# A change to a kernel

A Trainium2 kernel in Tile. Each change is traced through the code before it is run; then its result is given, and at the end why.

## The inputs

From the reference program:

~~~python
D_MODEL = 1024
BATCH = 1
SEQ = 1024
DEPTH = 1
DEC_BATCH = 1
DEC_SEQ = 256
PAST_LEN = 128
F32 = jnp.float32
N_MIXERS = 4
EXPAND = 2
E_WIDTH = EXPAND * D_MODEL
NORM_EPS = 1e-6
CHUNK = 64
HG_DK = 128
HG_HEADS = E_WIDTH // HG_DK
HG_DV = E_WIDTH // HG_HEADS
HY_EMB = 33
HY_BANDS = (HY_EMB - 1) // 2
HY_FH = 64
HY_INNER = 2
HY_SHORT = 3
HY_FAST_DECAY = 0.3
HY_SLOW_DECAY = 1.5
HY_TARGET = 1e-2
HY_FILTER_SCALE = 0.05
RT_HEADS = 4
RT_QK = D_MODEL
RT_DK = RT_QK // RT_HEADS
RT_DV = E_WIDTH // RT_HEADS
RT_ROPE_BASE = 10000.0
LRU_CONV = 4
LRU_BLOCKS = 16
LRU_BS = E_WIDTH // LRU_BLOCKS
LRU_C = 8.0
N_HG = len(range(0, DEPTH, N_MIXERS))
N_HY = len(range(1, DEPTH, N_MIXERS))
N_RT = len(range(2, DEPTH, N_MIXERS))
N_LRU = len(range(3, DEPTH, N_MIXERS))
kernel_name = 'hybrid_bidir_interleaved_encoder'
~~~

The reference program's inputs, by name, type and shape:

~~~text
x_prompt: float32 [1, 1024, 1024]
x_sample: float32 [1, 256, 1024]
c_prompt: float32 [1, 1024]
c_sample: float32 [1, 1024]
ada_w: float32 [1, 1024, 3072]
ada_b: float32 [1, 3072]
norm_g: float32 [1, 1024]
final_g: float32 [1024]
hg_lb: float32 [2, 2048]
hg_w_in: float32 [1, 1024, 10240]
hg_norm_g: float32 [1, 128]
hg_w_out: float32 [1, 2048, 1024]
hy_w_in: float32 [0, 1024, 8192]
hy_b_in: float32 [0, 8192]
hy_conv_w: float32 [0, 3, 6144]
hy_conv_b: float32 [0, 6144]
hy_f_w1: float32 [0, 33, 64]
hy_f_b1: float32 [0, 64]
hy_f_w2: float32 [0, 2, 64, 64]
hy_f_b2: float32 [0, 2, 64]
hy_f_wout: float32 [0, 64, 4096]
hy_f_freq: float32 [0, 64]
hy_skip: float32 [0, 2048]
hy_w_out: float32 [0, 2048, 1024]
rt_w_in: float32 [0, 1024, 6144]
rt_gn_g: float32 [0, 2048]
rt_w_out: float32 [0, 2048, 1024]
lru_w_in: float32 [0, 1024, 4096]
lru_conv_w: float32 [0, 4, 2048]
lru_conv_b: float32 [0, 2048]
lru_gate_w: float32 [0, 2, 2, 16, 128, 128]
lru_gate_b: float32 [0, 2, 2, 2048]
lru_lambda: float32 [0, 2, 2048]
lru_w_out: float32 [0, 2048, 1024]
~~~

## The kernel

This version passes the check below.

~~~python
import itertools
from contextlib import ExitStack
import concourse.bass as bass
import concourse.tile as tile
from concourse import bass_utils, mybir
from concourse.masks import make_identity
from concourse._compat import with_exitstack
F32 = mybir.dt.float32
F32R = mybir.dt.float32r
U8 = mybir.dt.uint8
U32 = mybir.dt.uint32
AF = mybir.ActivationFunctionType
ALU = mybir.AluOpType
PE = mybir.EngineType.PE
PSUM = bass.MemoryType.PSUM
DRAM = bass.MemoryType.DRAM
P = 128
D = 1024
KT = D // P
E = 2048
NH = 16
TP = 1024
TS = 256
T = TP + TS
NT = T // P
C = 64
EPS = 1e-6
SEGS = ((0, 512), (512, 512), (1024, 256))
HP = 400
LAG = (1.6,1.6)
PACE = (1.2,1.2)
LAG_LAST = 3.0
PACE_LAST = 0.8
PACE_TAIL = 0.9
LEAD = 5
FIRST = (0, 8)
LAST = (7, 9)
@with_exitstack
def kernel_body(
    ctx: ExitStack,
    tc: tile.TileContext,
    x_prompt: bass.AP,
    x_sample: bass.AP,
    c_prompt: bass.AP,
    c_sample: bass.AP,
    ada_w: bass.AP,
    ada_b: bass.AP,
    norm_g: bass.AP,
    final_g: bass.AP,
    hg_lb: bass.AP,
    hg_w_in: bass.AP,
    hg_norm_g: bass.AP,
    hg_w_out: bass.AP,
    y_prompt: bass.AP,
    y_sample: bass.AP,
):
    nc = tc.nc
    pe, act, dve, pool, sp = nc.tensor, nc.scalar, nc.vector, nc.gpsimd, nc.sync
    w_in = hg_w_in[0].rearrange("(k p) n -> p k n", p=P)
    xs = [x_prompt[0, j * P:(j + 1) * P, :] for j in range(TP // P)] + \
         [x_sample[0, j * P:(j + 1) * P, :] for j in range(TS // P)]
    ys = [y_prompt[0, j * P:(j + 1) * P, :] for j in range(TP // P)] + \
         [y_sample[0, j * P:(j + 1) * P, :] for j in range(TS // P)]
    const = ctx.enter_context(tc.tile_pool(name="const", bufs=1))
    dram = ctx.enter_context(tc.tile_pool(name="dram", bufs=1, space=DRAM))
    ps = ctx.enter_context(tc.tile_pool(name="ps", bufs=1, space=PSUM))
    u_dram = dram.tile([P, NH - 1, T], F32, name="u_dram")
    u_last = dram.tile([P, 1, T], F32, name="u_last")
    gate_dram = dram.tile([2, D], F32, name="gate_dram")
    def pj_bank(name):
        return ps.tile([P, 512], F32, tag="pj", bufs=3, name=name)
    def tu_bank(name):
        return ps.tile([P, 512], F32, tag="tu", bufs=2, name=name)
    ident = const.tile([P, P], F32, name="ident")
    make_identity(nc, ident)
    eps_t = const.tile([P, 1], F32, name="eps_t")
    pool.memset(eps_t, EPS)
    ones_r = const.tile([P, P], F32R, name="ones_r")
    dve.memset(ones_r.bitcast(F32), 1.0 / P)
    lbT = const.tile([P, 2 * NH + 1], F32, name="lbT")
    f_scale = const.tile([P, NH], F32, name="f_scale")
    f_bias = const.tile([P, NH], F32, name="f_bias")
    k_bias = const.tile([P, NH], F32, name="k_bias")
    k_scale = const.tile([P, NH], F32, name="k_scale")
    ng_half = const.tile([P, 1], F32, name="ng_half")
    mod = const.tile([P, 2, KT, 2], F32, name="mod")
    csT = const.tile([P, KT, 2], F32, name="csT")
    wp = tc.alloc_tile_pool(name="wp", bufs=1, side="right")
    hpool = tc.alloc_tile_pool(name="hpool", bufs=1, side="right")
    h_hi = [hpool.tile([P, KT, sl], F32R, name=f"h_hi{i}") for i, (_, sl) in enumerate(SEGS)]
    h_lo = [hpool.tile([P, KT, sl], F32R, name=f"h_lo{i}") for i, (_, sl) in enumerate(SEGS)]
    def load_raw(src, name):
        raw = wp.tile([P, 1024], F32, tag="raw", bufs=2, name=f"{name}_r")
        a, b = src.shape[1], src.shape[2]
        sp.dma_start(raw.rearrange("p (a b) -> p a b", a=a), src)
        return raw, name, a
    def split_w(raw, name, a):
        hi = wp.tile([P, 1024], F32R, tag="whi", bufs=3, name=f"{name}_h")
        lo = wp.tile([P, 1024], F32R, tag="wlo", bufs=3, name=f"{name}_l")
        act.copy(hi, raw)
        pool.tensor_tensor(lo, raw, hi.bitcast(F32), ALU.subtract)
        return (hi.rearrange("p (a b) -> p a b", a=a), lo.rearrange("p (a b) -> p a b", a=a))
    order = []
    for e in range(NH):
        if e % 2 == 0:
            order += [("q", e), ("ff", e), ("v", e), ("fb", e), ("z", e)]
        else:
            order += [("ff", e), ("q", e), ("fb", e), ("z", e)]
    col = {"q": 0, "ff": E, "fb": 2 * E, "z": 4 * E}
    ready = {}
    def fetch_raw(i):
        kind, e = order[i]
        if kind == "v":
            return [load_raw(w_in[:, 4 * j:4 * j + 4, 3 * E + e * P:3 * E + (e + 2) * P], f"wv{e}_{j}")
                    for j in range(2)]
        c = col[kind] + e * P
        return load_raw(w_in[:, :, c:c + P], f"w{kind}{e}")
    def split(i, raw):
        ready[i] = [split_w(*r) for r in raw] if order[i][0] == "v" else split_w(*raw)
    def fetch(i):
        if i < len(order):
            split(i, fetch_raw(i))
    p0 = tc.alloc_tile_pool(name="p0", bufs=1)
    ada3 = ada_w[0].rearrange("(k p) n -> p k n", p=P)
    xT = [p0.tile([P, KT, sl], F32, name=f"xT{i}") for i, (_, sl) in enumerate(SEGS)]
    xts, p_acc, aws, raws, mrows = {}, {}, {}, {}, {}
    late_h = ((1, 0), (2, 0))
    def load_x(j):
        xts[j] = p0.tile([P, D], F32, tag="xj", bufs=4, name=f"xj{j}")
        sp.dma_start(xts[j], xs[j])
    def load_mod(r):
        for k0 in range(0, KT, 4):
            for i in range(2):
                aws[r, k0, i] = p0.tile([P, 4, 256], F32, tag="aw", bufs=7, name=f"aw{r}_{k0}_{i}")
                sp.dma_start(aws[r, k0, i], ada3[:, k0:k0 + 4, i * D + r * 256:i * D + (r + 1) * 256])
    def norm_x(j):
        xj = xts[j]
        sq = p0.tile([P, D], F32, tag="sq", bufs=1, name=f"sq{j}")
        ssum = p0.tile([P, 1], F32, tag="ssum", bufs=4, name=f"ssum{j}")
        rst = p0.tile([P, 1], F32, tag="rst", bufs=4, name=f"rst{j}")
        act.activation(sq, xj, AF.Square, accum_out=ssum)
        act.activation(rst, ssum, AF.Sqrt, bias=eps_t, scale=1.0 / D)
        dve.reciprocal(rst, rst)
        dve.tensor_scalar_mul(xj, xj, rst)
    def transpose_x(j):
        xj = xts[j]
        si = min(j // 4, 2)
        c = slice(j * P - SEGS[si][0], (j + 1) * P - SEGS[si][0])
        for h in range(2):
            xp = tu_bank(f"xp{j}_{h}")
            for i in range(4):
                k = 4 * h + i
                pe.transpose(xp[:, i * P:(i + 1) * P], xj[:, k * P:(k + 1) * P], ident)
            (act.copy if h and j % 4 else dve.tensor_copy)(
                xT[si][:, 4 * h:4 * h + 4, c], xp.rearrange("p (i c) -> p i c", i=4))
    def make_h(si, r):
        grp = 0 if SEGS[si][0] < TP else 1
        hv = [xT[si][:, k, :] for k in (2 * r, 2 * r + 1)]
        hi = [h_hi[si][:, k, :] for k in (2 * r, 2 * r + 1)]
        lo = [h_lo[si][:, k, :] for k in (2 * r, 2 * r + 1)]
        shift, scale = [[mod[:, s, k, grp:grp + 1] for k in (2 * r, 2 * r + 1)] for s in range(2)]
        act.activation(hv[0], hv[0], AF.Identity, bias=shift[0], scale=scale[0])
        dve.tensor_scalar(hv[1], hv[1], scale[1], shift[1], ALU.mult, ALU.add)
        dve.tensor_copy(hi[0], hv[0])
        act.copy(hi[1], hv[1])
        pool.tensor_tensor(lo[0], hv[0], hi[0].bitcast(F32), ALU.subtract)
        dve.tensor_tensor(lo[1], hv[1], hi[1].bitcast(F32), ALU.subtract)
    def mod_mm(r):
        acc = mod_ps[:, (r % 2) * 256:(r % 2) * 256 + P]
        for k in range(KT):
            for j in range(4):
                pe.matmul(acc[32 * j:32 * j + 2], csT[:, k, :],
                          aws[r, k // 4 * 4, j // 2][:, k % 4, (j % 2) * P:(j % 2 + 1) * P],
                          start=k == 0, stop=k == KT - 1)
        mrows[r] = p0.tile([P, P], F32, tag="mrow", bufs=2, name=f"mrow{r}")
        dve.tensor_copy(mrows[r], acc)
    def mod_tr(r):
        tr = mod_ps[:, (r % 2) * 256 + P:(r % 2 + 1) * 256]
        pe.transpose(tr, mrows[r], ident)
        i2 = slice(2 * r, 2 * r + 2)
        dst = mod[:, :, i2, :]
        dve.tensor_tensor(dst, tr.rearrange("p (s i r) -> p s i r", s=2, r=32)[:, :, :, 0:2],
                          abT[:, :2, i2].broadcast_to([P, 2, 2, 2]), ALU.add)
        dve.scalar_tensor_tensor(dst[:, 1], dst[:, 1], 1.0, abT[:, 2, i2].broadcast_to([P, 2, 2]),
                                 ALU.add, ALU.mult)
        for si in range(3):
            if (si, r) not in late_h:
                make_h(si, r)
    def first_project(r, accs):
        for i, si in accs:
            hi, lo = ready[i]
            for k in (2 * r, 2 * r + 1):
                for n, (a, h) in enumerate(((hi, h_hi), (hi, h_lo), (lo, h_hi))):
                    pe.matmul(p_acc[i, si], a[:, k, :], h[si][:, k, :],
                              start=k == n == 0, stop=k == KT - 1 and n == 2)
    with tc.manual_schedule():
        crow = p0.tile([2 * KT, P], F32, name="crow")
        sp.dma_start(crow[:KT], c_prompt.rearrange("o (k p) -> (o k) p", p=P))
        sp.dma_start(crow[KT:], c_sample.rearrange("o (k p) -> (o k) p", p=P))
        lbrow = p0.tile([2 * NH + 1, P], F32, name="lbrow")
        sp.dma_start(lbrow[:2 * NH], hg_lb.rearrange("l (h p) -> (l h) p", p=P))
        sp.dma_start(lbrow[2 * NH:], hg_norm_g)
        abn = p0.tile([24, P], F32, name="abn")
        sp.dma_start(abn[:16], ada_b[0, :2 * D].rearrange("(a p) -> a p", p=P))
        sp.dma_start(abn[16:], norm_g.rearrange("o (a p) -> (o a) p", p=P))
        for j in range(4):
            load_x(j)
        raws[0] = fetch_raw(0)
        load_mod(0)
        raws[1] = fetch_raw(1)
        lb_ps = tu_bank("lb_ps")
        pe.transpose(lb_ps[:, 96:112], crow, ident[:16, :16])
        act.activation(csT, lb_ps[:, 96:112].rearrange("p (c k) -> p k c", c=2), AF.Silu)
        pe.transpose(lb_ps[:, :2 * NH + 1], lbrow, ident[:2 * NH + 1, :2 * NH + 1])
        pe.transpose(lb_ps[:, 64:88], abn, ident[:24, :24])
        dve.tensor_copy(lbT, lb_ps[:, :2 * NH + 1])
        abT = p0.tile([P, 3, KT, 1], F32, name="abT")
        dve.tensor_copy(abT, lb_ps[:, 64:88].rearrange("p (s i o) -> p s i o", s=3, o=1))
        mod_ps = ps.tile([P, 512], F32, tag="ob", bufs=1, name="mod_ps")
        dve.memset(mod_ps, 0.0)
        def rows(j0, j1):
            norm_x(j0)
            for j in range(j0, j1):
                if j + 1 < j1:
                    norm_x(j + 1)
                transpose_x(j)
                if j + 4 < NT:
                    load_x(j + 4)
        rows(0, 4)
        for i in range(2):
            split(i, raws[i])
            p_acc[i, 0] = pj_bank(f"pf{i}_0")
            p_acc[i, 1] = ps.tile([P, 512], F32, tag="sc", bufs=2, name=f"pf{i}_1")
        mod_mm(0)
        load_mod(1)
        mod_tr(0)
        rows(4, 8)
        make_h(1, 0)
        first_project(0, ((0, 0), (1, 0)))
        rows(8, NT)
        make_h(2, 0)
        for i in range(2):
            p_acc[i, 2] = tu_bank(f"pf{i}_2")[:, :256]
        for r in range(1, 4):
            mod_mm(r)
            if r < 3:
                load_mod(r + 1)
            first_project(r - 1, ((0, 1),))
            mod_tr(r)
            first_project(r - 1, ((1, 1), (0, 2), (1, 2)))
            first_project(r, ((0, 0), (1, 0)))
        fetch(2)
        first_project(3, ((0, 1), (1, 1), (0, 2), (1, 2)))
        e0 = p0.tile([P, NH], F32, name="e0")
        e1 = p0.tile([P, NH], F32, name="e1")
        mx = p0.tile([P, NH], F32, name="mx")
        dve.tensor_tensor(mx, lbT[:, :NH], lbT[:, NH:2 * NH], ALU.max)
        dve.tensor_tensor(e0, lbT[:, :NH], mx, ALU.subtract)
        dve.tensor_tensor(e1, lbT[:, NH:2 * NH], mx, ALU.subtract)
        act.activation(e0, e0, AF.Exp)
        act.activation(e1, e1, AF.Exp)
        dve.tensor_tensor(e1, e1, e0, ALU.add)
        dve.reciprocal(e1, e1)
        dve.tensor_tensor(e0, e0, e1, ALU.mult)
        dve.tensor_scalar(f_scale, e0, -0.5, 0.5, ALU.mult, ALU.add)
        dve.tensor_tensor(f_bias, e0, f_scale, ALU.add)
        dve.tensor_scalar_mul(k_bias, f_scale, 0.5)
        dve.tensor_scalar_mul(k_scale, f_scale, -0.5)
        dve.tensor_scalar_mul(ng_half, lbT[:, 2 * NH:2 * NH + 1], 0.5)
    def gate_rows():
        aws, acc = {}, []
        def load(k):
            aws[k] = wp.tile([P, 1024], F32, tag="raw", bufs=2, name=f"awg{k}")
            sp.dma_start(aws[k], ada_w[0, k * P:(k + 1) * P, 2 * D:])
        def step(k):
            if k == 0:
                acc.append(pj_bank("gacc"))
            for j in range(4):
                pe.matmul(acc[0][32 * j:32 * j + 2, :256], csT[:, k, :], aws[k][:, j * 256:(j + 1) * 256],
                          start=k == 0, stop=k == KT - 1)
            if k < KT - 1:
                load(k + 1)
                return
            grow = pp.tile([P, 512], F32, tag="kt", bufs=2, name="grow")
            gb_ = grow[:, 256:]
            dve.memset(gb_, 0.0)
            for j in range(4):
                for c in range(2):
                    sp.dma_start(gb_[32 * j + c:32 * j + c + 1],
                                 ada_b[:, 2 * D + j * 256:2 * D + (j + 1) * 256])
            for j in range(4):
                r = slice(32 * j, 32 * j + 2)
                dve.tensor_tensor(grow[r, :256], gb_[r], acc[0][r, :256], ALU.add)
                sp.dma_start(gate_dram[:, j * 256:(j + 1) * 256], grow[32 * j:32 * j + 2, :256])
        load(0)
        return [lambda k=k: step(k) for k in range(KT)]
    p0.release()
    pp = tc.alloc_tile_pool(name="pp", bufs=1, reuse_waits="tile")
    reset = pp.tile([P, 512], U8, name="reset")
    pool.memset(reset, 1)
    pool.memset(reset.rearrange("p (n c) -> p n c", c=C)[:, :, 0:1], 0)
    m_fw = pp.tile([P, P], F32, name="m_fw")
    m_bw = pp.tile([P, P], F32, name="m_bw")
    pool.memset(m_fw, 1.0)
    pool.memset(m_bw, 1.0)
    pool.affine_select(m_fw, m_fw, pattern=[[1, P]], compare_op=ALU.is_ge, fill=0.0,
                       base=0, channel_multiplier=-1)
    pool.affine_select(m_bw, m_bw, pattern=[[-1, P]], compare_op=ALU.is_ge, fill=0.0,
                       base=0, channel_multiplier=1)
    a_bw = pp.tile([P, 4, P], F32, name="a_bw")
    pool.memset(a_bw, 0.0)
    def t4(tag, bufs, name, si, dt=F32):
        w = SEGS[si][1]
        return pp.tile([P, w], dt, tag=f"{tag}_{w}", bufs=bufs[0] if w == 512 else bufs[1], name=name)
    def chunks(t):
        return t.rearrange("p (n c) -> p n c", c=C)
    def halves(t):
        return t.rearrange("p (n a c) -> p n a c", a=2, c=C)
    v_t, g_t, k_t, q_t, z_t = {}, {}, {}, {}, {}
    f_t, dec_t, a_t, s_t = {}, {}, {}, {}
    def evac_gate(d):
        def f(e, si, acc):
            g = t4("g", (6, 3), f"g{e}_{d}_{si}", si)
            ins = act.activation(g, acc, AF.Tanh, scale=0.5)
            k = t4("k", (3, 2), f"k{e}_{d}_{si}", si)
            pool.tensor_scalar(k, g, k_scale[:, e:e + 1], k_bias[:, e:e + 1], ALU.mult, ALU.add)
            g_t[e, d, si], k_t[e, d, si] = g, k
            return ins
        return f
    def evac_silu(tag, dst):
        def f(e, si, acc):
            t = t4(tag, (3, 1) if tag == "q" else (3, 1), f"{tag}{e}_{si}", si)
            ins = act.activation(t, acc, AF.Tanh, scale=0.5)
            dve.scalar_tensor_tensor(t, t, 1.0, acc, ALU.add, ALU.mult)
            dst[e, si] = t
            return ins
        return f
    evac = {"q": evac_silu("q", q_t), "z": evac_silu("z", z_t), "ff": evac_gate(0), "fb": evac_gate(1)}
    seg_order = {"q": (0, 1, 2), "z": (1, 0, 2), "ff": (0, 1, 2), "fb": (1, 0, 2)}
    def project(kind, e, w, segs):
        hi, lo = w
        for si in segs:
            s0, sl = SEGS[si]
            acc = pj_bank(f"p{kind}{e}_{si}")
            n = 0
            for k in range(KT):
                for a, h in ((hi, h_hi), (hi, h_lo), (lo, h_hi)):
                    pe.matmul(acc[:, :sl], a[:, k, :], h[si][:, k, :],
                              start=n == 0, stop=n == 3 * KT - 1)
                    n += 1
                if k == KT - 1:
                    with tc.high_priority(offset=HP):
                        last = evac[kind](e, si, acc[:, :sl])
                yield 0.65 * sl / 512
            if kind == "q" and (e, 0, si) in f_t:
                queries(e, 0, si)
        if kind in ("ff", "fb") and (len(segs) == 3 or segs == (2,)):
            with tc.issue_after(last.ins):
                gates(e, 0 if kind == "ff" else 1)
    def project_v(e, w):
        for t in range(NT):
            acc = pj_bank(f"pv{e}_{t}")
            si = min(t // 4, 2)
            c = slice(t * P - SEGS[si][0], (t + 1) * P - SEGS[si][0])
            n = 0
            for k in range(KT):
                hi, lo = w[k // 4]
                for h, a in ((h_hi, hi), (h_hi, lo), (h_lo, hi)):
                    pe.matmul(acc[:, :2 * P], h[si][:, k, c], a[:, k % 4, :],
                              start=n == 0, stop=n == 3 * KT - 1)
                    n += 1
                if k == KT - 1:
                    with tc.high_priority(offset=HP):
                        v = pp.tile([P, 2 * P], F32, tag="v", bufs=10, name=f"vt{e}_{t}")
                        dve.tensor_copy(v, acc[:, :2 * P])
                        v_t[e, t] = v[:, :P]
                        v_t[e + 1, t] = v[:, P:]
                yield 0.33
    def gates(e, d):
        for si in seg_order["ff" if d == 0 else "fb"]:
            g = g_t[e, d, si]
            act.activation(g, g, AF.Ln, bias=f_bias[:, e:e + 1], scale=f_scale[:, e:e + 1])
        mid, last = (32, 63) if d == 0 else (31, 0)
        ca, cb = (0, 1) if d == 0 else (1, 0)
        for si in seg_order["ff" if d == 0 else "fb"]:
            s0, sl = SEGS[si]
            nb, nch = sl // P, sl // C
            g, k = g_t[e, d, si], k_t.pop((e, d, si))
            gs = g if d == 0 else g[:, ::-1]
            dve.tensor_tensor_scan(gs, reset[:, :sl], gs, 0.0, ALU.mult, ALU.add)
            qe = t4("qe", (2, 1), f"qe{e}_{d}_{si}", si)
            ke = t4("ke", (2, 1), f"ke{e}_{d}_{si}", si)
            ku = t4("ku", (2, 1), f"ku{e}_{d}_{si}", si)
            xx = t4("xx", (2, 1), f"xx{e}_{d}_{si}", si)
            g3 = chunks(g)
            dve.tensor_tensor(chunks(qe), g3, g3[:, :, mid:mid + 1].broadcast_to([P, nch, C]), ALU.subtract)
            dve.tensor_tensor(chunks(ku), g3[:, :, last:last + 1].broadcast_to([P, nch, C]), g3, ALU.subtract)
            act.activation(ke, qe, AF.Exp, scale=-1.0)
            act.activation(qe, qe, AF.Exp)
            act.activation(ku, ku, AF.Exp)
            act.activation(g, g, AF.Exp)
            g4, k4, u4, x4 = (halves(t) for t in (g, k, ku, xx))
            dec = pp.tile([P, nb, 2, 1], F32, tag="dec", bufs=4, name=f"dec{e}_{d}_{si}")
            dve.tensor_copy(dec, g4[:, :, :, last:last + 1])
            ds_ = pp.tile([P, nb], F32, tag="decs", bufs=8, name=f"decs{e}_{d}_{si}")
            dve.tensor_tensor(ds_, dec[:, :, 0, 0], dec[:, :, 1, 0], ALU.mult)
            dec_t[e, d, si] = ds_
            dve.tensor_tensor(x4[:, :, ca], u4[:, :, ca], k4[:, :, ca], ALU.mult)
            pool.tensor_tensor(u4[:, :, ca], x4[:, :, ca], dec[:, :, cb].broadcast_to([P, nb, C]), ALU.mult)
            dve.tensor_tensor(u4[:, :, cb], u4[:, :, cb], k4[:, :, cb], ALU.mult)
            dve.tensor_tensor(ke, ke, k, ALU.mult)
            f_t[e, d, si] = (qe, ke, ku, x4, dec)
            if (e, si) in q_t:
                queries(e, d, si)
    def queries(e, d, si):
        nb = SEGS[si][1] // P
        ca, cb = (0, 1) if d == 0 else (1, 0)
        qe, _, _, x4, dec = f_t[e, d, si]
        q, g4 = q_t[e, si], halves(g_t[e, d, si])
        q4 = halves(q)
        dve.tensor_tensor(x4[:, :, cb], g4[:, :, cb], q4[:, :, cb], ALU.mult)
        pool.tensor_tensor(g4[:, :, cb], x4[:, :, cb], dec[:, :, ca].broadcast_to([P, nb, C]), ALU.mult)
        dve.tensor_tensor(g4[:, :, ca], g4[:, :, ca], q4[:, :, ca], ALU.mult)
        dve.tensor_tensor(qe, qe, q, ALU.mult)
    def attention(e):
        kts, sc_bank = {}, {}
        def used(d, si):
            b0 = SEGS[si][0] // P
            return [(b, b - b0) for b in range(b0, b0 + SEGS[si][1] // P) if b not in (LAST, FIRST)[d]]
        def keys(d, si):
            ku = f_t[e, d, si][2]
            bl = used(d, si)
            tp = tu_bank(f"kt{e}_{d}_{si}")
            for b, i in bl:
                c = slice(i * P, (i + 1) * P)
                pe.transpose(tp[:, c], ku[:, c], ident)
            kt = pp.tile([P, 512], F32, tag="kt", bufs=2, name=f"kts{e}_{d}_{si}")
            c = slice(bl[0][1] * P, (bl[-1][1] + 1) * P)
            dve.tensor_copy(kt[:, c], tp[:, c])
            kts[d, si] = kt
        def states(d, si):
            kt = kts[d, si]
            bl = used(d, si)
            up = tu_bank(f"up{e}_{d}_{si}")
            for b, i in bl if d == 0 else bl[::-1]:
                c = slice(i * P, (i + 1) * P)
                pe.matmul(up[:, c], kt[:, c], v_t[e, b], start=True, stop=True)
            for b, i in bl if d == 0 else bl[::-1]:
                c = slice(i * P, (i + 1) * P)
                s = pp.tile([P, P], F32, tag=f"s{d}", bufs=8, name=f"s{e}_{d}_{b}")
                if b in (FIRST, LAST)[d]:
                    dve.tensor_copy(s, up[:, c])
                else:
                    dve.scalar_tensor_tensor(s, s_t[d, b], dec_t[e, d, si][:, i:i + 1], up[:, c],
                                             ALU.mult, ALU.add)
                s_t[d, b + (1, -1)[d]] = s
        def scores(d, si):
            qe, ke, _, x4, _ = f_t[e, d, si]
            nb = SEGS[si][1] // P
            ca, cb = (0, 1) if d == 0 else (1, 0)
            sps = ps.tile([P, 4, P], F32, tag="sc", bufs=2, name=f"sc{e}_{d}_{si}")
            for i in range(nb):
                for c in (cb, ca):
                    o = i * P + c * C
                    pe.matmul(sps[c * C:(c + 1) * C, i, c * C:(c + 1) * C],
                              ke[:, o:o + C], qe[:, o:o + C], start=True, stop=True)
                pe.matmul(sps[ca * C:(ca + 1) * C, i, cb * C:(cb + 1) * C],
                          x4[:, i, ca], x4[:, i, cb], start=True, stop=True)
            sc_bank[0] = sps
            mshape = [P, nb, P]
            if d == 0:
                dve.memset(sps[32:64, :nb, 0:32], 0.0)
                dve.memset(sps[64:128, :nb, 0:64], 0.0)
                dve.memset(sps[96:128, :nb, 64:96], 0.0)
                a_t[si] = t4("aa", (2, 1), f"aa{e}_{si}", si)
                pool.memset(a_t[si], 0.0)
                dve.copy_predicated(a_t[si].rearrange("p (n c) -> p n c", c=P),
                                    m_fw.bitcast(U32).unsqueeze(1).broadcast_to(mshape), sps[:, :nb])
            else:
                dve.memset(sps[0:32, :nb, 32:64], 0.0)
                dve.memset(sps[0:64, :nb, 64:128], 0.0)
                dve.memset(sps[64:96, :nb, 96:128], 0.0)
                dve.copy_predicated(a_bw[:, :nb], m_bw.bitcast(U32).unsqueeze(1).broadcast_to(mshape),
                                    sps[:, :nb])
                pool.tensor_tensor(a_t[si].rearrange("p (n c) -> p n c", c=P),
                                   a_t[si].rearrange("p (n c) -> p n c", c=P), a_bw[:, :nb], ALU.add)
        obs, mss, left = {}, {}, {}
        def out(b):
            si = min(b // 4, 2)
            s0, sl = SEGS[si]
            i = b - s0 // P
            if si not in obs:
                if si == 2:
                    obs[si] = sc_bank[0][:, 2:].rearrange("p n c -> p (n c)")
                else:
                    obs[si] = ps.tile([P, 512], F32, tag="ob", bufs=1, name=f"ob{e}_{si}")
                left[si] = sl // P
            ob = obs[si]
            c = slice(i * P, (i + 1) * P)
            ops = [(v_t[e, b], a_t[si][:, c])]
            if b not in FIRST:
                ops.append((s_t[0, b], g_t[e, 0, si][:, c]))
            if b not in LAST:
                ops.append((s_t[1, b], g_t[e, 1, si][:, c]))
            for n, (l, r) in enumerate(ops):
                pe.matmul(ob[:, c], l, r, start=n == 0, stop=n == len(ops) - 1)
            left[si] -= 1
            if left[si] == 0:
                rs = pp.tile([P, 512], F32, tag="rs", bufs=1, name=f"rs{e}_{si}")[:, :sl]
                sh = pp.tile([P, 512], F32R, tag="sh", bufs=1, name=f"sh{e}_{si}")[:, :sl]
                sl_ = pp.tile([P, 512], F32R, tag="sl", bufs=1, name=f"sl{e}_{si}")[:, :sl]
                u = z_t.pop((e, si))
                act.activation(rs, ob[:, :sl], AF.Square)
                dve.tensor_copy(sh, rs)
                dve.tensor_tensor(sl_, rs, sh.bitcast(F32), ALU.subtract)
                dve.scalar_tensor_tensor(u, ob[:, :sl], ng_half, u, ALU.mult, ALU.mult)
                mss[si] = (sh, sl_, u, rs)
        def norm(si):
            s0, sl = SEGS[si]
            sh, slo, u, rs = mss[si]
            ms = tu_bank(f"ms{e}_{si}")
            pe.matmul(ms[:, :sl], ones_r, sh, start=True, stop=False)
            pe.matmul(ms[:, :sl], ones_r, slo, start=False, stop=True)
            act.activation(rs, ms[:, :sl], AF.Ln, bias=eps_t)
            act.activation(rs, rs, AF.Exp, scale=-0.5)
            pool.tensor_tensor(u, u, rs, ALU.mult)
            dst = u_dram[:, e, s0:s0 + sl] if e < NH - 1 else u_last[:, 0, s0:s0 + sl]
            sp.dma_start(dst, u)
        return [lambda f=f, a=a: f(*a) for f, a in (
            (keys, (0, 0)), (scores, (0, 0)), (keys, (0, 1)), (scores, (0, 1)), (states, (0, 0)),
            (keys, (0, 2)), (scores, (0, 2)), (states, (0, 1)), (states, (0, 2)),
            (keys, (1, 1)), (scores, (1, 1)), (keys, (1, 0)), (states, (1, 1)), (scores, (1, 0)),
            (out, (4,)), (out, (5,)), (out, (6,)), (out, (7,)), (keys, (1, 2)), (states, (1, 0)),
            (scores, (1, 2)), (out, (0,)), (norm, (1,)), (out, (1,)), (out, (2,)), (out, (3,)),
            (states, (1, 2)), (out, (9,)), (norm, (0,)), (out, (8,)))], lambda: norm(2)
    def pace_of(e):
        return PACE_LAST if e == NH - 1 else PACE[e % 2]
    def piece(todo):
        with tc.high_priority(offset=HP):
            todo.pop(0)()
    HALF = NH // 2
    wo_h, wo_l, ub, y_acc = {}, {}, {}, {}
    def load_wo(pl, e):
        wo_h[e] = pl.tile([P, D], F32R, name=f"wo_h{e}")
        wo_l[e] = pl.tile([P, D], F32R, name=f"wo_l{e}")
        raw = pa.tile([P, D], F32, tag="wraw", bufs=2, name=f"wo{e}_r")
        sp.dma_start(raw, hg_w_out[0, e * P:(e + 1) * P, :])
        act.copy(wo_h[e], raw)
        (pool if e % 3 == 2 else dve).tensor_tensor(wo_l[e], raw, wo_h[e].bitcast(F32), ALU.subtract)
    def load_u(j, half):
        pl, bufs = (pb, 2) if half else (pa, 3)
        ur = pa.tile([P, HALF, P], F32, tag="ur", bufs=3, name=f"ur{j}_{half}")
        uh = pl.tile([P, HALF, P], F32R, tag="uh", bufs=bufs, name=f"uh{j}_{half}")
        ul = pl.tile([P, HALF, P], F32R, tag="ul", bufs=bufs, name=f"ul{j}_{half}")
        c = slice(j * P, (j + 1) * P)
        if half:
            sp.dma_start(ur[:, :HALF - 1], u_dram[:, HALF:, c])
            sp.dma_start(ur[:, HALF - 1:], u_last[:, :, c])
        else:
            sp.dma_start(ur, u_dram[:, :HALF, c])
        act.copy(uh, ur)
        dve.tensor_tensor(ul, ur, uh.bitcast(F32), ALU.subtract)
        ub[j, half] = (uh, ul)
    y_tags = ("pj", "pj", "pj", "sc", "sc", "ob", "tu", "tu")
    y_bufs = {"pj": 3, "tu": 2, "sc": 2, "ob": 1}
    def y_bank(j, n):
        if (j, n) not in y_acc:
            tag = y_tags[(2 * j + n) % 8]
            y_acc[j, n] = ps.tile([P, 512], F32, tag=tag, bufs=y_bufs[tag], name=f"y{j}_{n}")
        return y_acc[j, n]
    def y_mm(j, ns, e):
        uh, ul = ub[j, e // HALF]
        for u, w, first, last in ((uh, wo_h, True, False), (uh, wo_l, False, False), (ul, wo_h, False, True)):
            for n in ns:
                pe.matmul(y_bank(j, n), u[:, e % HALF, :], w[e][:, n * 512:(n + 1) * 512],
                          start=first and e == 0, stop=last and e == NH - 1)
    def y_ahead():
        for e in range(HALF):
            for j, n in ((0, 0), (0, 1), (1, 0)):
                y_mm(j, (n,), e)
                yield 0.65
    with tc.manual_schedule(engines={PE}):
        for i in range(2):
            ready.pop(i)
            for si in (0, 1, 2):
                with tc.high_priority(offset=HP):
                    last = evac[order[i][0]](0, si, p_acc[i, si][:, :SEGS[si][1]])
        gates(0, 0)
        todo, held, extra = [], None, []
        credit, credit2, owner = 0.0, 0.0, 0
        for i, (kind, e) in enumerate(order):
            if i < 2:
                continue
            w = ready.pop(i)
            if kind == "v":
                gen = project_v(e, w)
            else:
                gen = project(kind, e, w, seg_order[kind])
            fetch(i + 1)
            if (kind, e) == ("ff", 1):
                extra = gate_rows()
            pace = pace_of(owner)
            for dt in gen:
                credit += dt
                credit2 += dt
                if todo and credit >= pace:
                    piece(todo)
                    credit -= pace
                if extra and credit2 >= 4.0:
                    extra.pop(0)()
                    credit2 = 0.0
            if kind == "fb":
                while todo:
                    piece(todo)
                todo, late = attention(e)
                if held:
                    todo.insert(3, held)
                held = late
                owner = e
                credit = pace_of(e) - (LAG_LAST if e == NH - 1 else LAG[e % 2])
        hpool.release()
        wp.release()
        pa = tc.alloc_tile_pool(name="pa", bufs=1, side="right", reuse_waits="tile")
        load_u(0, 0)
        load_wo(pa, 0)
        load_wo(pa, 1)
        load_u(1, 0)
        for e in range(2, HALF):
            load_wo(pa, e)
        load_u(2, 0)
        todo.append(held)
        for _ in range(LEAD):
            piece(todo)
        credit = 0.0
        for dt in y_ahead():
            credit += dt
            if todo and credit >= PACE_TAIL:
                piece(todo)
                credit -= PACE_TAIL
        while todo:
            piece(todo)
        pp.release()
        pb = tc.alloc_tile_pool(name="pb", bufs=1, reuse_waits="tile")
        for e in range(HALF, NH):
            load_wo(pb, e)
        load_u(0, 1)
        load_u(1, 1)
        fg = pb.tile([P, D], F32, name="fg")
        sp.dma_start(fg, final_g.partition_broadcast(P))
        gb = pb.tile([P, D], F32, name="gb")
        for e in range(HALF):
            y_mm(1, (1,), e)
        for e in range(HALF):
            y_mm(2, (0, 1), e)
        for j in range(NT):
            if j in FIRST:
                sp.dma_start(gb, gate_dram[FIRST.index(j), :].partition_broadcast(P))
            xj = pa.tile([P, D], F32, tag="wraw", bufs=2, name=f"xj2_{j}")
            sp.dma_start(xj, xs[j])
            if j + 3 < NT:
                load_u(j + 3, 0)
            if j < NT - 1:
                for e in range(HALF if j < 3 else 0, NH):
                    y_mm(j, (0, 1), e)
            else:
                for n in range(2):
                    for e in range(NH):
                        y_mm(j, (n,), e)
            if j + 2 < NT:
                load_u(j + 2, 1)
            yt = pb.tile([P, D], F32, tag="yt", bufs=1, name=f"yt{j}")
            ssum = pb.tile([P, 2], F32, tag="ssum2", bufs=2, name=f"ssum2_{j}")
            for n in range(2):
                c = slice(n * 512, (n + 1) * 512)
                dve.tensor_tensor(yt[:, c], y_bank(j, n), gb[:, c], ALU.mult)
                dve.tensor_tensor(yt[:, c], yt[:, c], xj[:, c], ALU.add)
                act.activation(y_bank(j, n), yt[:, c], AF.Square, accum_out=ssum[:, n:n + 1])
            rst = pb.tile([P, 1], F32, tag="rst2", bufs=2, name=f"rst2_{j}")
            dve.tensor_tensor(rst, ssum[:, 0:1], ssum[:, 1:2], ALU.add)
            act.activation(rst, rst, AF.Sqrt, bias=eps_t, scale=1.0 / D)
            dve.reciprocal(rst, rst)
            for n in range(2):
                c = slice(n * 512, (n + 1) * 512)
                dve.scalar_tensor_tensor(yt[:, c], yt[:, c], rst, fg[:, c], ALU.mult, ALU.mult)
                sp.dma_start(ys[j][:, c], yt[:, c])
        pb.release()
        pa.release()
_INS = ['x_prompt', 'x_sample', 'c_prompt', 'c_sample', 'ada_w', 'ada_b', 'norm_g', 'final_g',
        'hg_lb', 'hg_w_in', 'hg_norm_g', 'hg_w_out']
_OUTS = [((1, TP, D), 'float32'), ((1, TS, D), 'float32')]
def kernel(**inputs):
    import numpy as _np
    import concourse.bacc as _bacc
    import concourse.tile as _tile
    from concourse import mybir as _mybir
    from concourse.bass_utils import run_bass_kernel_spmd as _run
    nc = _bacc.Bacc("TRN2", target_bir_lowering=False, num_devices=1)
    arrays, args = {}, []
    for name in _INS:
        a = _np.ascontiguousarray(inputs[name])
        arrays[f"in_{name}_dram"] = a
        args.append(nc.dram_tensor(f"in_{name}_dram", a.shape, _mybir.dt.from_np(a.dtype), kind="ExternalInput").ap())
    for i, (shape, dtype) in enumerate(_OUTS):
        dt = _mybir.dt.from_np(_np.dtype(dtype))
        args.append(nc.dram_tensor(f"out_{i}_dram", shape, dt, kind="ExternalOutput").ap())
    with _tile.TileContext(nc) as tc:
        kernel_body(tc, *args)
    r = _run(nc, [arrays], core_ids=[0])
    return tuple(r.results[0][f"out_{i}_dram"] for i in range(len(_OUTS)))
~~~

## The check

Each version is built for the chip and then run in the instruction-level simulator with its race detector on. The run must end, and the outputs must be finite and agree with the reference within bounds. A version can fail by a data race, a semaphore race, a deadlock, NaN or inf, wrong values, a read of memory that it has not written, or a refusal by the build. The simulator fills memory that was never written with NaN and refuses most reads of bytes that still belong to an earlier tile. Tile gives a tile its slot at its first write; tiles of one tag take their slots in the order in which the code first writes them, while other ready work may be reordered; a deadlock over slots is found when the kernel is built.

## Change 1, to the kernel above

~~~diff
--- before.py
+++ after.py
@@ -124,15 +124,13 @@
     ada3 = ada_w[0].rearrange("(k p) n -> p k n", p=P)
     xT = [p0.tile([P, KT, sl], F32, name=f"xT{i}") for i, (_, sl) in enumerate(SEGS)]
     xts, p_acc, aws, raws, mrows = {}, {}, {}, {}, {}
-    late_h = ((1, 0), (2, 0))
     def load_x(j):
         xts[j] = p0.tile([P, D], F32, tag="xj", bufs=4, name=f"xj{j}")
         sp.dma_start(xts[j], xs[j])
-    def load_mod(r):
-        for k0 in range(0, KT, 4):
-            for i in range(2):
-                aws[r, k0, i] = p0.tile([P, 4, 256], F32, tag="aw", bufs=7, name=f"aw{r}_{k0}_{i}")
-                sp.dma_start(aws[r, k0, i], ada3[:, k0:k0 + 4, i * D + r * 256:i * D + (r + 1) * 256])
+    def load_mod(r, pieces=range(4)):
+        for k0, i in [(0, 0), (0, 1), (4, 0), (4, 1)][pieces[0]:pieces[-1] + 1]:
+            aws[r, k0, i] = p0.tile([P, 4, 256], F32, tag="aw", bufs=7, name=f"aw{r}_{k0}_{i}")
+            sp.dma_start(aws[r, k0, i], ada3[:, k0:k0 + 4, i * D + r * 256:i * D + (r + 1) * 256])
     def norm_x(j):
         xj = xts[j]
         sq = p0.tile([P, D], F32, tag="sq", bufs=1, name=f"sq{j}")
@@ -147,11 +145,11 @@
         si = min(j // 4, 2)
         c = slice(j * P - SEGS[si][0], (j + 1) * P - SEGS[si][0])
         for h in range(2):
-            xp = tu_bank(f"xp{j}_{h}")
+            xp = ps.tile([P, 512], F32, tag=("tu", "sc")[h], bufs=2, name=f"xp{j}_{h}")
             for i in range(4):
                 k = 4 * h + i
                 pe.transpose(xp[:, i * P:(i + 1) * P], xj[:, k * P:(k + 1) * P], ident)
-            (act.copy if h and j % 4 else dve.tensor_copy)(
+            (act.copy if h else dve.tensor_copy)(
                 xT[si][:, 4 * h:4 * h + 4, c], xp.rearrange("p (i c) -> p i c", i=4))
     def make_h(si, r):
         grp = 0 if SEGS[si][0] < TP else 1
@@ -183,9 +181,6 @@
                           abT[:, :2, i2].broadcast_to([P, 2, 2, 2]), ALU.add)
         dve.scalar_tensor_tensor(dst[:, 1], dst[:, 1], 1.0, abT[:, 2, i2].broadcast_to([P, 2, 2]),
                                  ALU.add, ALU.mult)
-        for si in range(3):
-            if (si, r) not in late_h:
-                make_h(si, r)
     def first_project(r, accs):
         for i, si in accs:
             hi, lo = ready[i]
@@ -206,8 +201,6 @@
         for j in range(4):
             load_x(j)
         raws[0] = fetch_raw(0)
-        load_mod(0)
-        raws[1] = fetch_raw(1)
         lb_ps = tu_bank("lb_ps")
         pe.transpose(lb_ps[:, 96:112], crow, ident[:16, :16])
         act.activation(csT, lb_ps[:, 96:112].rearrange("p (c k) -> p k c", c=2), AF.Silu)
@@ -218,27 +211,36 @@
         dve.tensor_copy(abT, lb_ps[:, 64:88].rearrange("p (s i o) -> p s i o", s=3, o=1))
         mod_ps = ps.tile([P, 512], F32, tag="ob", bufs=1, name="mod_ps")
         dve.memset(mod_ps, 0.0)
-        def rows(j0, j1):
-            norm_x(j0)
-            for j in range(j0, j1):
-                if j + 1 < j1:
-                    norm_x(j + 1)
-                transpose_x(j)
-                if j + 4 < NT:
-                    load_x(j + 4)
-        rows(0, 4)
+        def row(j):
+            if j + 2 < NT:
+                norm_x(j + 2)
+            transpose_x(j)
+            if j + 4 < NT:
+                load_x(j + 4)
+        norm_x(0)
+        norm_x(1)
+        for j in range(8):
+            row(j)
+            if j < 4:
+                load_mod(0, (j,))
+            if j == 3:
+                split(0, raws[0])
+                raws[1] = fetch_raw(1)
+            if j == 5:
+                load_mod(1, (0, 1, 2))
+            if j == 6:
+                split(1, raws[1])
+        mod_mm(0)
+        load_mod(1, (3,))
+        row(8)
+        mod_tr(0)
+        row(9)
         for i in range(2):
-            split(i, raws[i])
             p_acc[i, 0] = pj_bank(f"pf{i}_0")
             p_acc[i, 1] = ps.tile([P, 512], F32, tag="sc", bufs=2, name=f"pf{i}_1")
-        mod_mm(0)
-        load_mod(1)
-        mod_tr(0)
-        rows(4, 8)
-        make_h(1, 0)
+        for si in range(3):
+            make_h(si, 0)
         first_project(0, ((0, 0), (1, 0)))
-        rows(8, NT)
-        make_h(2, 0)
         for i in range(2):
             p_acc[i, 2] = tu_bank(f"pf{i}_2")[:, :256]
         for r in range(1, 4):
@@ -247,10 +249,17 @@
                 load_mod(r + 1)
             first_project(r - 1, ((0, 1),))
             mod_tr(r)
+            if r == 3:
+                raws[2] = fetch_raw(2)
+                wv = [split_w(*raws[2][0])]
+            for si in range(3):
+                make_h(si, r)
             first_project(r - 1, ((1, 1), (0, 2), (1, 2)))
-            first_project(r, ((0, 0), (1, 0)))
-        fetch(2)
-        first_project(3, ((0, 1), (1, 1), (0, 2), (1, 2)))
+            if r < 3:
+                first_project(r, ((0, 0), (1, 0)))
+        first_project(3, ((0, 0), (0, 1), (0, 2), (1, 0)))
+        ready[2] = wv + [split_w(*raws[2][1])]
+        first_project(3, ((1, 1), (1, 2)))
         e0 = p0.tile([P, NH], F32, name="e0")
         e1 = p0.tile([P, NH], F32, name="e1")
         mx = p0.tile([P, NH], F32, name="mx")
@@ -458,7 +467,7 @@
             qe, ke, _, x4, _ = f_t[e, d, si]
             nb = SEGS[si][1] // P
             ca, cb = (0, 1) if d == 0 else (1, 0)
-            sps = ps.tile([P, 4, P], F32, tag="sc", bufs=2, name=f"sc{e}_{d}_{si}")
+            sps = next(sc_ring)
             for i in range(nb):
                 for c in (cb, ca):
                     o = i * P + c * C
@@ -469,17 +478,11 @@
             sc_bank[0] = sps
             mshape = [P, nb, P]
             if d == 0:
-                dve.memset(sps[32:64, :nb, 0:32], 0.0)
-                dve.memset(sps[64:128, :nb, 0:64], 0.0)
-                dve.memset(sps[96:128, :nb, 64:96], 0.0)
                 a_t[si] = t4("aa", (2, 1), f"aa{e}_{si}", si)
                 pool.memset(a_t[si], 0.0)
                 dve.copy_predicated(a_t[si].rearrange("p (n c) -> p n c", c=P),
                                     m_fw.bitcast(U32).unsqueeze(1).broadcast_to(mshape), sps[:, :nb])
             else:
-                dve.memset(sps[0:32, :nb, 32:64], 0.0)
-                dve.memset(sps[0:64, :nb, 64:128], 0.0)
-                dve.memset(sps[64:96, :nb, 96:128], 0.0)
                 dve.copy_predicated(a_bw[:, :nb], m_bw.bitcast(U32).unsqueeze(1).broadcast_to(mshape),
                                     sps[:, :nb])
                 pool.tensor_tensor(a_t[si].rearrange("p (n c) -> p n c", c=P),
@@ -586,6 +589,10 @@
                 with tc.high_priority(offset=HP):
                     last = evac[order[i][0]](0, si, p_acc[i, si][:, :SEGS[si][1]])
         gates(0, 0)
+        sc_banks = [ps.tile([P, 4, P], F32, tag="sc", bufs=2, name=f"sc{i}") for i in range(2)]
+        for t in sc_banks:
+            dve.memset(t, 0.0)
+        sc_ring = itertools.cycle(sc_banks)
         todo, held, extra = [], None, []
         credit, credit2, owner = 0.0, 0.0, 0
         for i, (kind, e) in enumerate(order):
~~~

### Trace

1. Hunks in order.
 - `late_h` goes. `load_mod` gains `pieces` (tag `aw`, 7 slots).
 - `transpose_x` puts h=1 in PSUM tag `sc` and evacuates it always on ACT.
 - `mod_tr` no longer calls `make_h`.
 - `load_mod(0)` and `raws[1]` move later. `rows` becomes `row` with norms two ahead, and the loads, splits and `mod_mm(0)` are interleaved.
 - `make_h` for all segments is called explicitly. The r=3 projections and the split of `raws[2]` are reordered (tags `raw` 2, `whi`/`wlo` 3).
 - `scores` takes `next(sc_ring)` instead of a new `sc` tile, and six PSUM memsets are removed.
 - Two persistent `sc` banks are allocated and zeroed after `gates(0, 0)`.

2. Names. `itertools` is already imported. `sc_ring` is assigned in `kernel_body` before any `scores` piece runs, so the closure finds it. No printed line still reads `late_h` or `rows`. `load_mod(0, (j,))` slices `[j:j+1]`; `(0, 1, 2)` gives `[0:3]`; the default `range(4)` gives all four. Keys match `aws[r, k // 4 * 4, j // 2]`.

3. `aw` slots, with every engine in written order here. Trips j=0..3 take slots 0–3, and j=5 takes 4–6, seven in all. The eighth, `load_mod(1, (3,))`, needs the first tile free, and `mod_mm(0)`, its last reader, stands just before it. At r=1, `load_mod(2)` takes tiles 9–12: three replace r=0 tiles, read by `mod_mm(0)`, and one replaces the first r=1 tile, read by `mod_mm(1)` above. The same holds at r=2 for `load_mod(3)`. There is no cycle.

4. Row order. x0–x3 are loaded up front, then `norm_x(0)`, `norm_x(1)`. Row 0 norms x2, transposes x0 and loads x4 into x0's slot. Row 2 norms x4, loaded in row 0. Row 7 norms x9, loaded in row 5. Rows 8 and 9 norm and load nothing. Each load waits only on a transpose written before it. `ssum` and `rst` with four slots hold the two norms ahead.

5. PSUM in the prologue. `tu` receives lb_ps, then xp0_0 and so on; `sc` receives xp0_1 to xp9_1. After row 9, `pf0_1`, `pf1_1` take `sc` and `pf*_2` take `tu`, first written by `first_project` after the last evacuations. Could a `pf` tile be written before a transpose tile of its tag? No: `row(9)` precedes all `first_project` calls.

6. `make_h` ordering. `make_h(si, 0)` follows `mod_tr(0)` and `row(9)`, so mod slices 0–1 and all of `xT` exist. In the loop, `mod_tr(r)` precedes `make_h(si, r)`; the only projection in between is `first_project(r - 1, ((0, 1),))`, which reads the previous pair of k.

7. Is each accumulation fed each pair once? (0,0) and (1,0): r=0 before the loop, 1 and 2 inside under `if r < 3`, 3 after. (0,1), (1,1), (0,2), (1,2): r-1 = 0, 1, 2 inside, 3 after. `start` falls at k=0 and `stop` at k=7, so the counts are right.

8. Weight slots. `raw`: fetch 0 and 1, then the two `v` halves reuse them after `split(0)` (j=3) and `split(1)` (j=6). `whi`: q, ff and `wv[0]` fill three. The fourth replaces q's, whose last readers, (0,0), (0,1), (0,2) for r=3, stand before `ready[2] = wv + ...`. The remaining (1,1), (1,2) read ff's slot. `ready[2]` is a list of two pairs, as `w[k // 4]` expects.

9. Removed memsets: are the bytes they covered still read as data? For d=0, ca=0 and cb=1, so matmuls write quadrants (0,0), (1,1), and rows 0–63 by columns 64–127. `m_fw` is 1 where column ≥ row, all inside those. The unwritten quadrant is masked and `a_t` is zeroed first. For d=1, `m_bw` keeps column ≤ row, inside (0,0), (1,1), and rows 64–127 by columns 0–63. The old memsets left the within-32 triangles nonzero, so the mask alone already had to reject values.

10. Does `copy_predicated` read unwritten PSUM? It reads all of `sps[:, :nb]`, including the unwritten quadrant. `dve.memset(t, 0.0)` writes each whole bank first; afterwards it holds older scores or output blocks, finite. `start=True` clears only written bits and not data, as the Trainium skill's PSUM page states, and every score matmul uses `start=True`, so neither stale data nor a stale bit enters a sum.

11. Could a masked score now be inf where a memset hid it? The matmul produced the same value before, and `copy_predicated` does not select it. The gate has a lower bound from `e0`, and for moderate gates 63 steps of the log stay well short of fp32 overflow. The input distributions are not printed, so a small doubt stays.

12. Ring and aliasing. Six scores per head give banks 0,1,0,1,0,1, so `scores(1, 2)` uses bank 1 and `obs[2]` is `sc_bank[0][:, 2:]` of it. `out(9)` and `out(8)` write columns 256–511, while `copy_predicated` read `[:, :2]` of the same bank. These are views of one tile, so tracked dependencies, kept by bank, order PE against DVE. The next head's `scores(0, 1)` returns to bank 1 and is written after out(8)'s square and the `u` product, so those reads are its tracked predecessors. Middle heads repeat this; the count of six keeps parity.

13. Slots at the ends. The sc0 and sc1 memsets wait for the evacuations of `pf0_1`, `pf1_1`, whose code precedes them and needs nothing from the new banks. At the tail, `y_ahead` uses (0,0), (0,1), (1,0), all tag `pj`; the first `sc` request is (1,1), index 3, after `while todo` has issued the last `out(8)`. Both ring tiles have no later access, so the slots come free.

14. Legality. The memset writes fp32 PSUM from DVE and the ACT copy reads PSUM; both are allowed. SBUF gains no new tag.

15. Weighing. No fault was found. The riskiest new access is `copy_predicated` over the quadrant no matmul writes, closed by `dve.memset(t, 0.0)` together with the masks; next is bank reuse after `obs[2]`, closed by tracking on the same tile. The forecast is that it passes.

Verdict before the run: it passes the check (chance of passing: 87 in 100).

### Result

The version produced NaN or inf.

~~~text
NonfiniteError: sc0_885 has 14 nonfinite elements, 0.0213623046875%
~~~

## Why change 1 failed

Another version passed the same check. Against the failing version:

~~~diff
--- before.py
+++ after.py
@@ -478,11 +478,15 @@
             sc_bank[0] = sps
             mshape = [P, nb, P]
             if d == 0:
+                dve.memset(sps[32:64, :nb, 0:32], 0.0)
+                dve.memset(sps[96:128, :nb, 64:96], 0.0)
                 a_t[si] = t4("aa", (2, 1), f"aa{e}_{si}", si)
                 pool.memset(a_t[si], 0.0)
                 dve.copy_predicated(a_t[si].rearrange("p (n c) -> p n c", c=P),
                                     m_fw.bitcast(U32).unsqueeze(1).broadcast_to(mshape), sps[:, :nb])
             else:
+                dve.memset(sps[0:32, :nb, 32:64], 0.0)
+                dve.memset(sps[64:96, :nb, 96:128], 0.0)
                 dve.copy_predicated(a_bw[:, :nb], m_bw.bitcast(U32).unsqueeze(1).broadcast_to(mshape),
                                     sps[:, :nb])
                 pool.tensor_tensor(a_t[si].rearrange("p (n c) -> p n c", c=P),
~~~

For d=0, `pe.matmul(sps[c * C:(c + 1) * C, i, c * C:(c + 1) * C], ke..., qe...)` fills whole 64×64 diagonal blocks. Entry (key s, query t) carries `exp(g_t - g_s)`. On the masked side, t < s, the exponent is positive and spans up to 63 gate steps. `ke` and `qe` are each centred on `mid` and span about half of that, so both factors can be finite while their product passes fp32's limit, near e^88.

Change 1 removed the memsets between matmul and `copy_predicated`, whose input is all of `sps[:, :nb]`. The initial `dve.memset(t, 0.0)` is no help, because every `scores` call rewrites these blocks. The message names bank `sc0`; 14 of 128 × 512 = 65536 is its percentage. The reader is likely `copy_predicated`; head and direction are not shown.

The repair zeroes the 32×32 corners that straddle `mid`, after the matmuls. The inf is still produced, then erased before the read, as in the kernel above. The 64×64 quadrant memsets stay out: no score matmul writes that quadrant for its direction.

The masks exclude the overflowed entries, so a true predicated select would not harm a chip. No chip run is shown.

The trace in hindsight. Step 11 asked the right question and closed it wrongly: "63 steps of the log stay well short of fp32 overflow" had no number behind it. An average of about 1.4 per step over 63 steps already overflows, and the gate's lower bound depends on unprinted inputs. Its other closure, "`copy_predicated` does not select it", treated an unselected element as unread, although the operand is the full `sps[:, :nb]`.

Step 10 called the bank's contents "finite" and checked only the unwritten quadrant. It also placed output blocks in either bank, whereas `obs[2]` always uses bank 1.

Step 9 held the clue: the memsets looked redundant beside the masks. `sps[32:64, :nb, 0:32]` and `sps[96:128, :nb, 64:96]` are exactly the masked corners across `mid`, where the growing halves of `ke` and `qe` meet. In the kernel above those lines erased the overflow before the read.

Step 15 carried this on: it named the unwritten quadrant as the riskiest access, while the fault lay in blocks that the matmuls do write. Step 6 has a harmless slip: `first_project(r - 1, ((0, 1),))` stands before `mod_tr(r)`, and no projection stands between `mod_tr(r)` and `make_h(si, r)`.

To carry over. When a change removes a clear of masked scores ahead of a predicated copy, bound the masked products, here `exp` over up to 63 gate steps. This checker rejects a nonfinite element still in the bank when it is read, even where the mask excludes it.
